# A change to a kernel

A Trainium2 kernel in raw Bass. Each change is traced through the code before it is run; then its result is given, and at the end why.

## The inputs

From the reference program:

~~~python
D_MODEL = 1024
BATCH = 1
SEQ = 128
DEPTH = 1
DEC_BATCH = 1
DEC_SEQ = 1024
PAST_LEN = 256
GRID_W = 64
HEAD_DIM = 64
N_HEADS = D_MODEL // HEAD_DIM
N_KV_HEADS = N_HEADS // 4
KV_GROUP = N_HEADS // N_KV_HEADS
ROPE_THETA = 10000.0
Q_BLOCK = 128
R_DK = 128
R_HEADS = D_MODEL // R_DK
R_DV = D_MODEL // R_HEADS
CHUNK = 64
D_FF = 2816
EPS = 1e-6
ATT_W = N_HEADS * HEAD_DIM
KV_W = N_KV_HEADS * HEAD_DIM
REC_K = R_HEADS * R_DK
REC_V = R_HEADS * R_DV
IN_WIDTHS = (ATT_W, KV_W, KV_W, REC_K, REC_K, REC_K, REC_V, REC_V, D_MODEL, D_MODEL)
IN_W = sum(IN_WIDTHS)
IN_SPLITS = tuple(int(s) for s in np.cumsum(IN_WIDTHS)[:-1])
kernel_name = "hybrid_gqa_hgrn2_diffusion_step"
_drawn_inputs = setup_inputs
def setup_inputs(seed: int = 0) -> dict:
    key = jax.random.key(seed)
    ks = jax.random.split(key, 24)
    d = D_MODEL
    def nrm(k, shape, s):
        return jax.random.normal(k, shape, jnp.float32) * s
    return {
        "x_prompt": nrm(ks[0], (BATCH, SEQ, d), 1.0),
        "x_sample": nrm(ks[1], (DEC_BATCH, DEC_SEQ, d), 1.0),
        "c": nrm(ks[2], (DEC_BATCH, d), 1.0),
        "cache_k": nrm(ks[3], (DEC_BATCH, DEPTH, PAST_LEN, N_KV_HEADS, HEAD_DIM), 1.0),
        "cache_v": nrm(ks[4], (DEC_BATCH, DEPTH, PAST_LEN, N_KV_HEADS, HEAD_DIM), 1.0),
        "state_hgrn": nrm(ks[5], (DEC_BATCH, DEPTH, 2, R_HEADS, R_DK, R_DV), 0.5),
        "c_ctx": nrm(ks[6], (d,), 1.0),
        "ada_w": nrm(ks[7], (DEPTH, d, 6 * d), 0.5 * d ** -0.5),
        "ada_b": nrm(ks[8], (DEPTH, 6 * d), 0.02),
        "norm1": 1.0 + nrm(ks[9], (DEPTH, d), 0.02),
        "norm2": 1.0 + nrm(ks[10], (DEPTH, d), 0.02),
        "w_in": nrm(ks[11], (DEPTH, d, IN_W), d ** -0.5),
        "q_norm": 1.0 + nrm(ks[12], (DEPTH, HEAD_DIM), 0.02),
        "k_norm": 1.0 + nrm(ks[13], (DEPTH, HEAD_DIM), 0.02),
        "hgrn_lb_logits": nrm(ks[14], (2, DEPTH + 1, REC_K), 0.1),
        "hgrn_norm": 1.0 + nrm(ks[15], (DEPTH, R_DV), 0.02),
        "w_o": nrm(ks[16], (DEPTH, d, d), d ** -0.5),
        "w_up": nrm(ks[17], (DEPTH, d, 2 * D_FF), d ** -0.5),
        "conv_w": nrm(ks[18], (DEPTH, 3, 2 * D_FF), 3 ** -0.5),
        "conv_b": nrm(ks[19], (DEPTH, 2 * D_FF), 0.02),
        "w_down": nrm(ks[20], (DEPTH, D_FF, d), D_FF ** -0.5),
        "final_norm": 1.0 + nrm(ks[21], (d,), 0.02),
    }
def setup_inputs(seed=0):
    import zlib
    import numpy as np
    out = dict(_drawn_inputs(seed))
    spreads = {}
    factors = {'cache_k': 8.0,
     'cache_v': 8.0,
     'state_hgrn': 8.0,
     'norm1': 2.889,
     'norm2': 8.0,
     'q_norm': 8.0,
     'k_norm': 7.841,
     'hgrn_norm': 8.0,
     'conv_b': 8.0,
     'final_norm': 7.484}
    for name, (base, spread) in spreads.items():
        noise = np.random.default_rng([zlib.crc32(name.encode()), seed]).standard_normal(out[name].shape)
        drawn = base * np.exp(spread * noise) if base else spread * noise
        out[name] = __import__('jax').numpy.asarray(drawn.astype(out[name].dtype))
    for name, factor in factors.items():
        out[name] = (out[name] * factor).astype(out[name].dtype)
    return out
~~~

## The kernel

This version passes the check below. Parts that the changes do not touch are left out, as marked.

~~~python
from contextlib import ExitStack
import concourse.bass as bass
from concourse import mybir
F32 = mybir.dt.float32
F32R = mybir.dt.float32r
BF16 = mybir.dt.bfloat16
ALU = mybir.AluOpType
ACT = mybir.ActivationFunctionType
LN_EXP = "natural_log_exp_and_others"
AX_X = mybir.AxisListType.X
P = 128
D = 1024
KC = D // P
T_CTX, T_LAT = 128, 1024
T = T_CTX + T_LAT
NT = T // P
G = 384
NG = T // G
HEAD = 64
NKV, GQ = 4, 4
# ... lines 21 to 24 left out
RH = 8
D_FF = 2816
FB = D_FF // P
# ... lines 28 to 33 left out
        self.eng, self.sem, self.base, self.n = eng, sem, base, 0
# ... lines 35 to 46 left out
def build(nc, a, outs):
    y_prompt, y_sample, out_k, out_v, out_state = outs
    rec_dram = nc.dram_tensor("rec_scratch", (RH, P, T), F32, kind="Internal").ap()
    mix_dram = nc.dram_tensor("mix_scratch", (KC, P, T), F32, kind="Internal").ap()
    w_in = a["w_in"][0].rearrange("(k p) (b c) -> b p k c", p=P, c=P)
    w_in64 = a["w_in"][0].rearrange("(k p) (b c) -> b p k c", p=P, c=HEAD)
    w_o = a["w_o"][0].rearrange("(k p) (b c) -> b p k c", p=P, c=P)
    w_up = a["w_up"][0].rearrange("(k p) (b c) -> b p k c", p=P, c=P)
    w_down = a["w_down"][0].rearrange("(f p) (j c) -> f p j c", p=P, c=P)
    with ExitStack() as ctx:
        def sb(name, shape, dt=F32, c=ctx):
            return c.enter_context(nc.sbuf_tensor(name, shape, dt))
        def pb(name, shape, dt=F32, c=ctx):
            return c.enter_context(nc.psum_tensor(name, shape, dt))
        sems = []
        def sem(name):
            sems.append(nc.alloc_semaphore(name))
            return sems[-1]
        HH = sb("act_hi", [P, KC, T], F32R)
        HL = sb("act_lo", [P, KC, T], F32R)
        ident = sb("ident", [P, P])
        ones = sb("ones", [P, P])
        CW = sb("conv_t", [P, 4, 2 * FB])
        MOD = sb("mod", [P, 48, 2])
        A1 = sb("a1", [P, KC, 2])
        A2 = sb("a2", [P, KC, 2])
# ... lines 73 to 76 left out
        W = (sb("w_raw", [P, 2, KC, P]), sb("w_hi", [P, 3, KC, P], F32R), sb("w_lo", [P, 3, KC, P], F32R))
        phase0(nc, a, sb, pb, sem, W, w_in, (B_RQ, B_RFF, B_RFB), HH, HL, ident, ones, CW, MOD, A1, A2, lb, lb1, lb1n, rgain)
        spent = sems[:]
        phase1(nc, a, sem, W, w_in64, HH, HL, ident, ones, lb, lb1, lb1n, rgain, w_in, rec_dram, out_state, spent)
        for done in spent:
            nc.release_semaphore(done)
        phase2(nc, a, sem, W, w_o, HH, HL, ident, w_in, w_in64, rec_dram, mix_dram, out_k, out_v)
        X1 = sb("resid_t", [P, KC, T])
        phase3(nc, a, sem, W, HH, HL, MOD, CW, A2, X1, w_o, w_up, w_down, ident, ones, y_prompt, y_sample)
def phase0(nc, a, sb_, pb_, sem, W, w_in, first_units, HH, HL, ident, ones, CW, MOD, A1, A2, lb, lb1, lb1n, rgain):
    with ExitStack() as ctx:
        def sb(name, shape, dt=F32):
            return ctx.enter_context(nc.sbuf_tensor(name, shape, dt))
        WR, WH, WL = W
        NCOL = 12
# ... lines 92 to 116 left out
        w_hi, w_split = sem("w0_hi"), sem("w0_split")
# ... lines 118 to 127 left out
        with nc.Block() as block:
            @block.sync
            def _(sp):
                sp.dma_start(ident[:, :], a["c_ident"]).then_inc(const_in, 16)
# ... lines 132 to 186 left out
            def _(pe):
# ... lines 188 to 200 left out
                def rows(c):
# ... lines 202 to 283 left out
def three_pass(nc, out, w_hi, w_lo, x_hi, x_lo, k, last):
    nc.tensor.matmul(out, w_hi, x_hi, start=(k == 0), stop=False)
    nc.tensor.matmul(out, w_hi, x_lo, start=False, stop=False)
    return nc.tensor.matmul(out, w_lo, x_hi, start=False, stop=last)
# ... lines 288 to 293 left out
def phase1(nc, a, sem, W, w_in64, HH, HL, ident, ones, lb, lb1, lb1n, rgain, w_in, rec_dram, out_state, spent):
    with ExitStack() as ctx:
        def sb(name, shape, dt=F32):
            return ctx.enter_context(nc.sbuf_tensor(name, shape, dt))
        def pb(name, shape):
            return ctx.enter_context(nc.psum_tensor(name, shape, F32))
        WR, WH, WL = W
# ... lines 301 to 306 left out
        RQ, RIT, RG, ZR = sb("rq", [P, T]), sb("ri_t", [P, T]), sb("rg", [P, T]), sb("zr", [P, T])
# ... lines 308 to 321 left out
        w_go, w_hi, w_split = sem("r_w_go"), sem("r_w_hi"), sem("r_w_split")
# ... lines 323 to 327 left out
        a_done, a_out, o_done, o_out = sem("r_a_done"), sem("r_a_out"), sem("r_o_done"), sem("r_o_out")
# ... lines 329 to 334 left out
        UNITS = (B_RQ, B_RFF, B_RFB, B_RI, B_ZR, B_RG)
        NU = len(UNITS)
        PG = NU * NG
        U_RQ, U_RFF, U_RFB, U_RI, U_ZR, U_RG = range(NU)
# ... lines 339 to 347 left out
        with nc.Block() as block:
            @block.sync
            def _(sp):
                sp.dma_start(M2[:, :], a["c_mask"]).then_inc(m_in, 16)
                def load(h, u):
                    sp.wait_ge(w_split, h * NU + (u - 2 + 1 + C_SPLIT))
                    sp.dma_start(WR[:, u % 2], w_in[h + UNITS[u]]).then_inc(raw_in[u % 2], 16)
# ... lines 355 to 531 left out
            def _(act):
                act.sem_inc(proj_out, C_OUT)
                def evacuate(h, u, g, dst, func):
                    n = NG * u + g
                    act.wait_ge(proj_done, h * PG + (n + 1 + C_PROJ))
                    nc.scalar.activation(dst[:, g * G:(g + 1) * G], proj[:, n % 2, 0:G], func).then_inc(proj_out, 1)
                def keys_values(r, j):
                    act.wait_ge(t_done, r * NT + j + 2)
                    nc.scalar.activation(TK[:, j].rearrange("p a b -> p (a b)"), t_bank(j)[:, 0:3 * P], ACT.Copy).then_inc(t_out, 1)
                def zr_gate(r):
                    act.wait_ge(proj_out, r * PG + (NG * U_ZR + NG + C_OUT))
                    nc.scalar.activation(ZR[:, :], ZR[:, :], ACT.Sigmoid).then_inc(zr_sig, 1)
                def out_evacuate(r, j):
                    if j == 0:
                        act.wait_ge(rec_store, r * 16 + 1)
                    act.wait_ge(o_done, r * NT + j + 2)
                    nc.scalar.activation(OT[:, j * P:(j + 1) * P], tps[:, j % 2, 0:P], ACT.Copy).then_inc(o_out, 1)
# ... lines 549 to 563 left out
                def rest_of_units(h, zr_free):
                    gate_logs(h)
                    evacuate(h, U_RI, 1, RIT, ACT.Copy)
                    evacuate(h, U_RI, 2, RIT, ACT.Copy)
                    gate_exps(h, 0)
                    if zr_free is not None:
# ... lines 570 to 577 stand in the diff
                for d in range(2):
                    for g in range(NG):
                        evacuate(0, U_RFF + d, g, SIG[:, d], ACT.Sigmoid)
                evacuate(0, U_RI, 0, RIT, ACT.Copy)
                rest_of_units(0, None)
                for g in range(NG):
                    evacuate(0, U_RG, g, RG, ACT.Silu)
                with act.Fori(0, RH - 1) as r:
                    act.wait_ge(dir_ready, r * 2 + 3)
                    for g in range(NG):
                        evacuate(r + 1, U_RQ, g, RQ, ACT.Silu)
# ... lines 589 to 618 left out
            def _(dve):
                dve.sem_inc(dir_ready, 1)
                dve.sem_inc(rec_ready, 1)
                dve.sem_inc(rec_store, 1)
                dve.sem_inc(st_store, 1)
                dve.sem_inc(ss_done, 1)
# ... lines 625 to 672 left out
                def mask_scores(r):
                    for j in range(NT):
                        dve.wait_ge(a_done, r * NT + j + 1)
                        if j >= 2:
                            dve.wait_ge(o_done, r * NT + j)
# ... lines 678 to 686 left out
                def gate_product(r):
                    dve.wait_ge(zr_sig, r + 1)
                    nc.vector.tensor_tensor(RG[:, :], RG[:, :], ZR[:, :], ALU.mult).then_inc(gate_ok, 1)
# ... lines 690 to 709 left out
                keys_values(r)
                chain_states(r)
                mask_scores(r)
                gate_product(r)
                normalise(r)
def phase2(nc, a, sem, W, w_o, HH, HL, ident, w_in, w_in64, rec_dram, mix_dram, out_k, out_v):
    with ExitStack() as ctx:
        def sb(name, shape, dt=F32):
            return ctx.enter_context(nc.sbuf_tensor(name, shape, dt))
        WR, W_HI, W_LO = W
        WX_HI, WX_LO = sb("w2_hi", [P, KC, P], F32R), sb("w2_lo", [P, KC, P], F32R)
        WH = [W_HI[:, 0], W_HI[:, 1], W_HI[:, 2], WX_HI[:, :, :]]
        WL = [W_LO[:, 0], W_LO[:, 1], W_LO[:, 2], WX_LO[:, :, :]]
# ... lines 723 to 734 left out
        ATT = sb("attn_t", [P, 2, T])
# ... lines 736 to 747 left out
        RR = sb("inv_sum", [HEAD, 512])
        RN = sb("inv_sum_check", [HEAD, 512])
        CK, CV = sb("cache_k_in", [P, 2, HEAD]), sb("cache_v_in", [P, 2, HEAD])
        GN = sb("qk_gain", [P, 5, HEAD])
        EPSB = sb("eps_a", [P, 1])
        ps = ctx.enter_context(nc.psum_tensor("att_ps", [P, 8, 512], F32))
        B_S, B_F, B_X, B_ST, B_PV, B_PROJ = 0, 1, 2, 3, 6, 6
        raw_in = [sem("a_raw_in0"), sem("a_raw_in1")]
        w_hi, w_split = sem("a_w_hi"), sem("a_w_split")
        proj_done, proj_out = sem("a_proj_done"), sem("a_proj_out")
        x_done, x_out = sem("a_x_done"), sem("a_x_out")
        f_done, f_out = sem("a_f_done"), sem("a_f_out")
        s_done, s_out, kh_out = sem("a_s_done"), sem("a_s_out"), sem("a_kh_out")
# ... lines 761 to 763 left out
        v_hi, v_ok = sem("a_v_hi"), sem("a_v_ok")
        st_done, ex_done, lo_done, pv_done = sem("a_st_done"), sem("a_ex_done"), sem("a_lo_done"), sem("a_pv_done")
# ... lines 766 to 771 stand in the diff
        NS = 9
        NSTEP = NKV * NS
        PER_KV = 1 + 10 * (NS - 1)
        SCALE = HEAD ** -0.5
        UNITS = [("g", 0, 0, 3), ("g", 0, 1, 0), ("q", 1, 1, 1), ("q", 1, 2, 2), ("q", 1, 0, 0), ("g", 1, 0, 3)]
        UNITS += [("q", 2, u, u) for u in range(3)] + [("g", 1, 1, 3)] + [("q", 3, u, u) for u in range(3)]
        UNITS += [("g", 2, 0, 3), ("g", 2, 1, 3), ("g", 3, 0, 3), ("g", 3, 1, 0)] + [("o", 0, u, u) for u in range(3)]
        UNIT_AT = {u[:3]: m for m, u in enumerate(UNITS)}
# ... lines 780 to 788 stand in the diff
            return s // NS, s % NS
        def keys(s):
# ... lines 791 to 796 left out
        def tile_of(s):
            kv, n = step_of(s)
            return n + 1 if kv + 1 < NKV and 1 <= n <= 7 else None
# ... lines 800 to 806 stand in the diff
        S_USES = [(("k", 0, g), B_S) for g in range(4)] + [(("c", 0), B_S)]
        PIECES = [(0, 0), (0, 1), (1, 0), (1, 1), (0, 2), (2, 0), (2, 1), (3, 0), (3, 1), (2, 2)]
        NP = len(PIECES)
        PIECES_AT = [(0, 1), (2,), (3, 4), (5,), (6, 7), (8,), (9,), (), (), ()]
        for s in range(NSTEP):
            kv, n = step_of(s)
            if n == 0 and kv + 1 < NKV:
                F_USES += [("t", kv, 0), ("t", kv, 1)]
            if tile_of(s) is not None:
                F_USES.append(("t", kv, tile_of(s)))
            F_USES += [("g", kv, g) for g in gates_of(s)]
            if s + 1 < NSTEP:
# ... lines 819 to 836 left out
        with nc.Block() as block:
            @block.sync
            def _(sp):
# ... lines 840 to 845 left out
                def load(m):
                    kind, kv, u, _ = UNITS[m]
                    dst = WR[:, m % 2]
                    if m >= 2:
                        sp.wait_ge(w_split, m - 1)
                    if kind == "g":
                        sp.dma_start(dst, w_in[kv * 2 + (B_ZA + u)]).then_inc(raw_in[m % 2], 16)
                    elif kind == "o":
                        sp.dma_start(dst, w_o[u]).then_inc(raw_in[m % 2], 16)
                    elif u < 2:
                        sp.dma_start(dst, w_in[kv * 2 + (B_Q + u)]).then_inc(raw_in[m % 2], 16)
                    else:
                        sp.dma_start(dst[:, :, 0:HEAD], w_in64[kv + 2 * B_K]).then_inc(raw_in[m % 2], 16)
                        sp.dma_start(dst[:, :, HEAD:P], w_in64[kv + 2 * B_V]).then_inc(raw_in[m % 2], 16)
# ... lines 860 to 865 left out
                def store_kv(kv):
                    sp.wait_ge(rope_ok, NS * kv + 1)
                    sp.dma_start(out_k[0, 0].rearrange("t h d -> h t d")[kv], QKV[:, 0, 4 * HEAD:5 * HEAD]).then_inc(kv_store, 16)
                    sp.dma_start(out_v[0, 0].rearrange("t h d -> h t d")[kv], QKV[:, 0, 5 * HEAD:6 * HEAD]).then_inc(kv_store, 16)
                def merge(kv):
                    for j in range(2):
                        sp.wait_ge(za_mul, 2 * kv + j + 1)
                        sp.dma_start(ZA[:, j, :], rec_dram[kv * 2 + j]).then_inc(rec_in, 16)
                    for j in range(2):
                        sp.wait_ge(mix_ok, 2 * kv + j + 1)
                        sp.dma_start(mix_dram[kv * 2 + j], ATT[:, j, :]).then_inc(mix_store, 16)
# ... lines 877 to 886 left out
                for m in (7, 8, 9, 10):
                    load(m)
# ... lines 889 to 891 left out
                for m in (11, 12, 13, 14):
                    load(m)
# ... lines 894 to 896 left out
                for m in (15, 16):
                    load(m)
                merge(2)
                sp.wait_ge(mix_store, 32 * (NKV - 1))
# ... lines 901 to 919 stand in the diff
                newtons = [0]
                def split(m):
# ... lines 922 to 937 left out
                    nc.gpsimd.tensor_copy(WH[slot], WR[:, m % 2]).then_inc(w_hi, 1)
                    pool.wait_ge(w_hi, m + 1)
                    nc.gpsimd.tensor_tensor(WL[slot], WR[:, m % 2], WH[slot].bitcast(F32), ALU.subtract).then_inc(w_split, 1)
# ... lines 941 to 967 left out
                def stage_q1(s):
# ... lines 969 to 975 left out
                    nc.gpsimd.tensor_tensor(QS1[:, :, HEAD:P], q, QS1[:, :, 0:HEAD].bitcast(F32), ALU.subtract).then_inc(qs1_ok, 1)
# ... lines 977 to 1003 left out
                def split_mixed(k):
                    pool.wait_ge(mixed_in, 16 * (k + 1))
                    pool.wait_ge(f_done, F_AT["g", NKV - 1, 5] + 1)
                    nc.gpsimd.tensor_copy(HH[:, k, :], MIXED).then_inc(mh_ok, 1)
                    pool.wait_ge(mh_ok, k + 1)
                    nc.gpsimd.tensor_tensor(HL[:, k, :], MIXED, HH[:, k, :].bitcast(F32), ALU.subtract).then_inc(ml_ok, 1)
                def last_mix(c):
                    t0, t1 = LAST_COLS[c]
                    pool.wait_ge(att_ok, NS * (NKV - 1) + t1 // P)
                    if c == 0:
                        pool.wait_ge(za_sig, NKV)
                        pool.wait_ge(last_rec, 32)
                    x, rows = ATT[:, :, t0:t1], slice(2 * (NKV - 1), 2 * NKV)
                    nc.gpsimd.tensor_tensor(x, x, ZA[:, :, t0:t1], ALU.mult).then_inc(lx_mul, 1)
                    pool.wait_ge(lx_mul, c + 1)
                    nc.gpsimd.tensor_tensor(x, x, REC[:, :, t0:t1], ALU.add).then_inc(lx_add, 1)
# ... lines 1020 to 1026 stand in the diff
                    pool.wait_ge(xg_ok, g + 1)
                    if g:
                        pool.wait_ge(rope_ok, 3 * g)
# ... lines 1030 to 1043 left out
                for s in range(NSTEP):
                    kv, n = step_of(s)
                    more = kv + 1 < NKV
# ... lines 1047 to 1056 left out
                    else:
# ... lines 1058 to 1062 left out
                        if n == 1 and more:
# ... lines 1064 to 1066 left out
                    for m in SPLIT_MID.get(s, ()):
# ... lines 1068 to 1070 left out
                    if s + 2 < NSTEP:
                        stage_q2(s + 2)
                    if s in MIXED_AT:
                        split_mixed(MIXED_AT[s])
                    for m in SPLIT_END.get(s, ()):
# ... lines 1076 to 1083 stand in the diff
            def _(pe):
                X, F = ps[:, B_X, :], ps[:, B_F, :]
                def projected(t):
                    if t >= 2:
                        pe.wait_ge(proj_out, t - 1)
                    bank = ps[:, B_PROJ + t % 2, 0:G]
                    token_tile(bank, t, 0, KC).then_inc(proj_done, 1)
                def token_tile(bank, t, k0, k1):
                    cols = slice(t * P, (t + 1) * P)
                    for k in range(k0, k1):
                        nc.tensor.matmul(bank, HH[:, k, cols], W_HI[:, :, k, :], start=(k == 0), stop=False)
                        nc.tensor.matmul(bank, HL[:, k, cols], W_HI[:, :, k, :], start=False, stop=False)
                        m = nc.tensor.matmul(bank, HH[:, k, cols], W_LO[:, :, k, :], start=False, stop=(k == KC - 1))
                    return m
                def tile_part(kv, t, k0, k1):
                    if k0 == 0:
                        if t == 0:
                            pe.wait_ge(w_split, max(UNIT_AT["q", kv + 1, u] for u in range(3)) + 1)
                        pe.wait_ge(f_out, F_AT["t", kv, t])
                    m = token_tile(F[:, 0:G], t, k0, k1)
                    if k1 == KC:
                        m.then_inc(f_done, 1)
# ... lines 1106 to 1111 left out
                def first_gates(n, k0, k1):
                    if k0 == 0:
                        if n % NG == 0:
                            pe.wait_ge(w_split, UNIT_AT["g", 0, n // NG] + 1)
# ... lines 1116 to 1119 left out
                def gate_part(kv, n, k0, k1):
                    if k0 == 0:
                        if n % NG == 0:
                            pe.wait_ge(w_split, UNIT_AT["g", kv, n // NG] + 1)
                        pe.wait_ge(f_out, F_AT["g", kv, n])
                    m = gate_group(F[:, 0:G], kv, n, k0, k1)
                    if k1 == KC:
                        m.then_inc(f_done, 1)
                def key_transposes(kv, g):
                    pe.wait_ge(s_out, S_FREE["k", kv, g])
# ... lines 1130 to 1173 left out
                def scores_t(s, i):
                    x = chunk(s, i)
                    if i == 0:
                        pe.wait_ge(x_out, X_AT["m", s] + 1)
                        pe.wait_ge(s_out, S_AT["k", s // NS, 0 if s % NS == 0 else 3] + 1)
# ... lines 1179 to 1217 left out
                q_part(1)
                scores_t(0, 0)
                first_gates(5, 6, KC)
# ... lines 1221 to 1238 stand in the diff
                    scores_t(s + 1, 0)
                    fill(1)
                    scores_t(s + 1, 1)
                    fill(1)
                    q_part(s + 2)
                def step(s):
                    kv, n = step_of(s)
                    t, gates = tile_of(s), gates_of(s)
                    more = kv + 1 < NKV
                    for i in range(10):
# ... lines 1249 to 1268 left out
                        else:
                            if more and i == 0:
                                key_transposes(kv + 1, 0)
                            if more and i == 2:
                                context_scores(s + 1)
                            if more and i in (4, 6, 8):
                                key_transposes(kv + 1, i // 2 - 1)
                            weighted(s, i)
                            if more and i == 5:
                                q_max_part(s + 1)
                            if more and i == 8:
                                scores_t(s + 1, 0)
                    if s + 2 < NSTEP:
                        q_part(s + 2)
                for s in range(NSTEP):
                    if s % NS == 0:
# ... lines 1285 to 1290 stand in the diff
                def norm_ln(c0, c1):
                    act.wait_ge(ss_ok, norms[0] + 1)
# ... lines 1293 to 1297 left out
                def projected_out(t):
                    act.wait_ge(proj_done, t + 1)
                    nc.scalar.activation(QKV[:, t, :], ps[:, B_PROJ + t % 2, 0:G], ACT.Copy).then_inc(proj_out, 1)
# ... lines 1301 to 1305 left out
                def first_gate_out(n):
                    act.wait_ge(proj_done, NT + n + 1)
                    u, g = divmod(n, NG)
                    nc.scalar.activation(ZA[:, u, g * G:(g + 1) * G], ps[:, B_PROJ + (NT + n) % 2, 0:G], ACT.Copy).then_inc(proj_out, 1)
                def gate_out(kv, n):
                    act.wait_ge(f_done, F_AT["g", kv, n] + 1)
                    act.wait_ge(mix_ok, 2 * kv)
                    u, g = divmod(n, NG)
                    nc.scalar.activation(ZA[:, u, g * G:(g + 1) * G], ps[:, B_F, 0:G], ACT.Copy).then_inc(f_out, 1)
                def tile_out(kv, t):
# ... lines 1316 to 1322 left out
                    nc.scalar.activation(R1[:, t % 2], ps[:, B_F, 0:QK], ACT.Square).then_inc(sq_ok, 1)
                    nc.scalar.activation(QKV[:, t, :], ps[:, B_F, 0:G], ACT.Copy).then_inc(f_out, 1)
                def keys_out(kv, g):
                    act.wait_ge(s_done, S_AT["k", kv, g] + 1)
                    w = len(key_group(g)) * P
                    nc.scalar.activation(KH[:, 3 * g * P:3 * g * P + w], ps[:, B_S, 0:w], ACT.Copy).then_inc(kh_out, 1)
                def q_out(s):
# ... lines 1330 to 1332 left out
                    nc.scalar.activation(QT1[:, s % 2, :], ps[:, B_X, :], ACT.Copy).then_inc(x_out, 1)
                def q_max_out(s):
# ... lines 1335 to 1337 left out
                    nc.scalar.activation(QT2[:, s % 2, :], ps[0:HEAD + 1, B_X, :], ACT.Copy).then_inc(x_out, 1)
# ... lines 1339 to 1354 left out
                def gate_sigmoid(kv):
                    act.wait_ge(f_out if kv else proj_out, F_AT["g", kv, 5] + 1 if kv else NT + 6)
# ... lines 1357 to 1389 left out
                def context_step(s):
                    kv = s // NS
                    go = kv + 1 < NKV
# ... lines 1393 to 1397 left out
                    if go:
                        tile_out(kv, 0)
                    q_max_out(s + 1)
                    if go:
# ... lines 1402 to 1405 left out
                    if go:
                        tile_out(kv, 1)
                    q_out(s + 2)
                def step(s):
# ... lines 1410 to 1416 stand in the diff
                        if t is not None and i == 4:
# ... lines 1418 to 1423 stand in the diff
                            q_max_out(s + 1)
                        if n == 8 and more:
# ... lines 1426 to 1458 left out
                for c in (2, 3):
                    t0, t1 = LAST_COLS[c]
                    act.wait_ge(lv_add, c - 1)
                    nc.scalar.activation(HH[:, 2 * (NKV - 1):2 * NKV, t0:t1], ATT[:, :, t0:t1], ACT.Copy).then_inc(lv_hi, 1)
            @block.vector
            def _(dve):
# ... lines 1465 to 1571 left out
                def context_step(s):
                    kv = s // NS
                    go = kv + 1 < NKV
# ... lines 1575 to 1589 left out
                def step(s):
                    kv, n = step_of(s)
                    t = tile_of(s)
                    more = kv + 1 < NKV
# ... lines 1594 to 1646 left out
                def last_mix(c):
                    t0, t1 = LAST_COLS[c]
                    dve.wait_ge(att_ok, NS * (NKV - 1) + t1 // P)
                    if c == 2:
                        dve.wait_ge(za_sig, NKV)
                        dve.wait_ge(last_rec, 32)
                    x = ATT[:, :, t0:t1]
                    nc.vector.tensor_tensor(x, x, ZA[:, :, t0:t1], ALU.mult).then_inc(lv_mul, 1)
                    dve.wait_ge(lv_mul, c - 1)
                    nc.vector.tensor_tensor(x, x, REC[:, :, t0:t1], ALU.add).then_inc(lv_add, 1)
                def last_low(c):
                    t0, t1 = LAST_COLS[c]
                    rows = slice(2 * (NKV - 1), 2 * NKV)
                    dve.wait_ge(lv_hi, c - 1)
                    nc.vector.tensor_tensor(HL[:, rows, t0:t1], ATT[:, :, t0:t1], HH[:, rows, t0:t1].bitcast(F32), ALU.subtract)
                s = NSTEP - 1
                last_mix(2)
# ... lines 1664 to 1666 left out
                dve.wait_ge(r_ref, 2 * s + 1)
                nc.vector.tensor_tensor(RR[:, :], RR[:, :], RN[:, :], ALU.mult).then_inc(r_ref, 1)
                normalise(s)
                last_mix(3)
                last_low(2)
                last_low(3)
def phase3(nc, a, sem, W, HH, HL, MOD, CW, A2, X1, w_o, w_up, w_down, ident, ones, y_prompt, y_sample):
    with ExitStack() as ctx:
        def sb(name, shape, dt=F32):
            return ctx.enter_context(nc.sbuf_tensor(name, shape, dt))
        W_RAW, WH, WL = W
        WX_RAW = sb("w3_raw", [P, KC, P])
        WR = [W_RAW[:, 0], W_RAW[:, 1], WX_RAW[:, :, :]]
        with ExitStack() as early:
            BIG = early.enter_context(nc.sbuf_tensor("w3_units", [P, 10, KC, P], F32R))
            LN = early.enter_context(nc.sbuf_tensor("norm_ws", [P, 6, G], F32))
# ... lines 1683 to 1685 left out
        GH, GL, GH2, GL2 = (sb(n, [P, T], F32R) for n in ("gated_hi", "gated_lo", "gated_hi2", "gated_lo2"))
        LN_LEFT = sb("norm_ws_left", [P, 6 * G - T])
        SQ, PRE, ACC, RSB = LN[:, 0:2, :], LN[:, 2:4, :], LN[:, 4, :], LN[:, 5, :]
        Y = sb("xy", [P, 3, D])
        SS, RS = sb("ss5", [P, NT]), sb("rs5", [P, NT])
        EPSB = sb("eps5", [P, 1])
        ps = ctx.enter_context(nc.psum_tensor("ffn_ps", [P, 8, 512], F32))
        x_in = [sem(f"o_x_in{i}") for i in range(3)]
        o_raw = [sem(f"o_raw_in{i}") for i in range(3)]
        o_hi, o_split = sem("o_w_hi"), sem("o_w_split")
        xt_done, xt_out = sem("o_xt_done"), sem("o_xt_out")
        o_done, res_ok = sem("o_proj_done"), sem("o_res_ok")
        l_sq, acc_ok, ss_done, ss_sqrt, rs_ok = sem("o_sq_ok"), sem("o_acc_ok"), sem("o_ss_done"), sem("o_ss_sqrt"), sem("o_rs_ok")
        pre_ok, hi_ok, lo_ok = sem("o_pre_ok"), sem("o_hi_ok"), sem("o_lo_ok")
        RING_UP, RING = 3, 5
        up, dn = ps[:, 0:RING_UP, :], ps[:, RING_UP:8, :]
        raw_in = [sem(f"f_raw_in{i}") for i in range(3)]
        w_go, w_hi = sem("f_w_go"), sem("f_w_hi")
        w_split = [sem(f"f_w_split{i}") for i in range(3)]
# ... lines 1705 to 1724 left out
            return out
        TAPS = [len(last_taps(g)) for g in range(NG)]
        def taps_at(s, g):
# ... lines 1728 to 1734 stand in the diff
        with nc.Block() as block:
            @block.sync
            def _(sp):
                def load_x(t):
                    if t >= 3:
                        sp.wait_ge(xt_done, 2 * (t - 2))
                    sp.dma_start(Y[:, t % 3, :], x_rows(t)).then_inc(x_in[t % 3], 16)
                def load_unit(j):
                    if j >= 6:
# ... lines 1744 to 1753 stand in the diff
                for s in range(2):
                    sp.wait_ge(o_split, 4 + s)
                    sp.dma_start(WR[s], w_up[s * FB]).then_inc(raw_in[s], 16)
                for t in range(6, NT):
                    load_x(t)
                sp.wait_ge(o_done, KC * NG)
                sp.dma_start(FN[:, :], a["final_norm"].partition_broadcast(P)).then_inc(fn_in, 16)
                def load(s, f):
                    sp.wait_ge(w_split[s], f + 1)
                    sp.dma_start(WR[s], (w_up[f], w_up[f + FB], w_down[f])[s]).then_inc(raw_in[s], 16)
                with sp.Fori(0, FB - 1) as f:
                    load(0, f + 1)
                    load(1, f + 1)
                    load(2, f)
                load(2, FB - 1)
                for t in range(NT):
                    sp.wait_ge(yc if t < Y_DVE else yd, t + 1 if t < Y_DVE else t - Y_DVE + 1)
                    sp.dma_start(y_prompt[0] if t == 0 else y_sample[0, (t - 1) * P:t * P, :], Y[:, t % 3, :]).then_inc(st[t % 3], 16)
                for i in range(3):
                    sp.wait_ge(st[i], 16 * (NT // 3))
            @block.gpsimd
            def _(pool):
# ... lines 1776 to 1782 stand in the diff
                def split_first(s):
                    pool.wait_ge(raw_in[s], 16)
                    pool.wait_ge(o_done, 2 * KC + s + 1)
                    nc.gpsimd.tensor_copy(WH[:, s], WR[s]).then_inc(w_hi, 1)
                    pool.wait_ge(w_hi, s + 1)
                    nc.gpsimd.tensor_tensor(WL[:, s], WR[s], WH[:, s].bitcast(F32), ALU.subtract).then_inc(w_split[s], 1)
# ... lines 1789 to 1805 left out
                def split(s, f, n):
# ... lines 1807 to 1811 left out
                    pool.sem_inc(w_go, 1)
                    nc.gpsimd.tensor_copy(WH[:, s], WR[s]).then_inc(w_hi, 1)
                    pool.wait_ge(w_hi, n)
                    nc.gpsimd.tensor_tensor(WL[:, s], WR[s], WH[:, s].bitcast(F32), ALU.subtract).then_inc(w_split[s], 1)
# ... lines 1816 to 1821 left out
                nc.gpsimd.tensor_copy(WH[:, 0], WR[2]).then_inc(w_hi, 1)
                pool.wait_ge(w_hi, 3 * FB)
                nc.gpsimd.tensor_tensor(WL[:, 0], WR[2], WH[:, 0].bitcast(F32), ALU.subtract).then_inc(w_split[2], 1)
                pool.wait_ge(fn_in, 16)
                for t in range(Y_DVE):
                    pool.wait_ge(ys, t + 1)
                    nc.gpsimd.tensor_tensor(Y[:, t % 3, :], Y[:, t % 3, :], FN[:, :], ALU.mult).then_inc(yc, 1)
            @block.tensor
            def _(pe):
                pe.sem_inc(up_done, C_UP)
                pe.sem_inc(dn_done, 1)
                def up_part(f):
                    for s in range(2):
                        pe.wait_ge(w_split[s], f + 2)
                        for g in range(NG):
                            n = NG * s + g
                            pe.wait_ge(up_out, f * 6 + (n - RING_UP + 1 + C_UO))
# ... lines 1839 to 1842 left out
                def up_by_group(f, groups):
                    for n, (s, g) in enumerate(LAST):
                        pe.wait_ge(w_split[s], f + 2)
                        pe.wait_ge(up_out, f * 6 + (n - RING_UP + 1 + C_UO))
                        c0, c1 = groups[g], groups[g + 1]
                        for k in range(KC):
                            m = three_pass(nc, up[:, n % RING_UP, 0:c1 - c0], WH[:, s, k], WL[:, s, k],
                                           HH[:, k, c0:c1], HL[:, k, c0:c1], k, k == KC - 1)
                        m.then_inc(up_done, 1)
                def down_part(f):
                    pe.wait_ge(w_split[2], f + 2)
                    pe.wait_ge(gl_ok, f + 2)
                    for j in range(KC):
                        for g in range(NG):
                            n = NG * j + g
                            before = n - RING if n >= RING else max(m for m in range(ND) if m % RING == n) - ND
                            pe.wait_ge(dn_out, f * ND + (before + 1 + C_DN))
                            three_pass(nc, dn[:, n % RING, 0:G], WH[:, 2, j], WL[:, 2, j],
# ... lines 1861 to 1866 stand in the diff
                        pe.wait_ge(res_ok, n - 3)
                    for k in range(KC):
                        m = three_pass(nc, ps[:, B_OUT + n % 4, 0:G], OH[j][:, k], OL[j][:, k],
                                       HH[:, k, g * G:(g + 1) * G], HL[:, k, g * G:(g + 1) * G], k, k == KC - 1)
                    m.then_inc(o_done, 1)
                def x_tile(t):
                    pe.wait_ge(x_in[t % 3], 16 * (t // 3 + 1))
                    for q in range(2):
                        n = 2 * t + q
# ... lines 1876 to 1882 stand in the diff
                    if g:
                        pe.wait_ge(ss_sqrt, g)
                    nc.tensor.matmul(ps[:, B_SS, 0:G], ones[:, :], ACC, start=True, stop=True).then_inc(ss_done, 1)
# ... lines 1886 to 1893 left out
                            square_sums(g - 1)
                pe.wait_ge(xt_out, 2 * NT)
# ... lines 1896 to 1901 stand in the diff
                        m = three_pass(nc, up[:, n % RING_UP, 0:G], WH[:, s, k], WL[:, s, k],
                                       HH[:, k, g * G:(g + 1) * G], HL[:, k, g * G:(g + 1) * G], k, k == KC - 1)
# ... lines 1904 to 1906 left out
                pe.wait_ge(res_ok, KC * NG)
# ... lines 1908 to 1932 left out
                pe.wait_ge(w_split[2], FB)
                pe.wait_ge(gl_ok, FB)
                for n in range(ND + 2):
# ... lines 1936 to 1938 left out
                    if n >= 2:
                        if n == 2:
                            pe.wait_ge(w_split[2], FB + 1)
# ... lines 1942 to 1949 left out
            def _(act):
                act.sem_inc(up_out, C_UO)
# ... lines 1952 to 1958 stand in the diff
                        act.wait_ge(ss_done, g)
                    if j == 1 and g:
# ... lines 1961 to 1963 left out
                    nc.scalar.activation(SQ[:, j % 2, :] if j else ACC, X1[:, j, g * G:(g + 1) * G], ACT.Square).then_inc(l_sq, 1)
                def root_mean(g):
                    act.wait_ge(ss_done, g + 1)
                    nc.scalar.activation(RSB, ps[:, B_SS, 0:G], ACT.Sqrt, scale=1.0 / D, bias=EPSB[:, 0:1]).then_inc(ss_sqrt, 1)
# ... lines 1968 to 1991 left out
                for n, (s, g) in enumerate(FIRST):
# ... lines 1993 to 1995 left out
                    nc.scalar.activation(C[:, s, cols], up[:, n % RING_UP, 0:G], ACT.Identity,
                                         scale=CW[:, 1, s * FB:s * FB + 1], bias=CW[:, 3, s * FB:s * FB + 1]).then_inc(up_out, 1)
# ... lines 1998 to 2000 left out
                nc.scalar.activation(GH[:, :], GF[:, :], ACT.Copy).then_inc(gh_ok, 1)
                with act.Fori(1, FB - 1) as f:
                    for s in range(2):
                        act.wait_ge(g_ok, f + 1)
                        for g in range(NG):
# ... lines 2006 to 2011 left out
                            nc.scalar.activation(C[:, s, cols], up[:, n % RING_UP, 0:G], ACT.Identity, scale=tap, bias=bias).then_inc(up_out, 1)
# ... lines 2013 to 2211 left out
def kernel(**inputs):
# ... lines 2213 to 2222 left out
    outs = [nc.dram_tensor(f"out_{i}", s, F32, kind="ExternalOutput").ap() for i, s in enumerate(_OUTS)]
# ... lines 2224 to 2226 left out
~~~

## The check

Each version is built for the chip and then run in the instruction-level simulator with its race detector on. The run must end, and the outputs must be finite and agree with the reference within bounds. A version can fail by a data race, a semaphore race, a deadlock, NaN or inf, wrong values, a read of memory that it has not written, or a refusal by the build. The simulator fills memory that was never written with NaN and refuses most reads of bytes that still belong to an earlier tile.

## Change 1, to the kernel above

~~~diff
--- before.py
+++ after.py
@@ -570,8 +570,8 @@
                         act.wait_ge(gate_ok, zr_free)
                     evacuate(h, U_ZR, 0, ZR, ACT.Copy)
                     evacuate(h, U_ZR, 1, ZR, ACT.Copy)
+                    evacuate(h, U_ZR, 2, ZR, ACT.Copy)
                     gate_exps(h, 1)
-                    evacuate(h, U_ZR, 2, ZR, ACT.Copy)
                 for g in range(NG):
                     evacuate(0, U_RQ, g, RQ, ACT.Silu)
                 act.wait_ge(zero_ok, 3)
@@ -766,6 +766,7 @@
         r_ln, r_est, r_chk, r_ref, att_ok = sem("a_r_ln"), sem("a_r_est"), sem("a_r_chk"), sem("a_r_ref"), sem("a_att_ok")
         za_sig, za_mul, rec_in, mix_ok, mix_store = sem("a_za_sig"), sem("a_za_mul"), sem("a_rec_in"), sem("a_mix_ok"), sem("a_mix_store")
         mixed_in, mh_ok, ml_ok, last_rec = sem("a_mixed_in"), sem("a_mixed_hi"), sem("a_mixed_lo"), sem("a_last_rec")
+        lx_lo, pre_in = sem("a_lx_lo"), sem("a_pre_in")
         lx_mul, lx_add, lx_hi, lv_mul, lv_add, lv_hi = (sem("a_lx_mul"), sem("a_lx_add"), sem("a_lx_hi"),
                                                         sem("a_lv_mul"), sem("a_lv_add"), sem("a_lv_hi"))
         ck_in, cv_in, kv_store, const_in, set_ok = sem("a_ck_in"), sem("a_cv_in"), sem("a_kv_store"), sem("a_const_in"), sem("a_set_ok")
@@ -780,9 +781,9 @@
         LANDED = []
         for m, u in enumerate(UNITS):
             LANDED.append((LANDED[m - 2] if m >= 2 else 0) + (32 if u[0] == "q" and u[2] == 2 else 16))
-        MIXED_AT = {32: 0, 33: 2, 34: 4}
+        MIXED_AT = {31: 0, 32: 2, 33: 4}
         SPLIT_MID = {8: (7,), 17: (11,)}
-        SPLIT_END = {3: (5,), 7: (6,), 8: (8,), 13: (9,), 16: (10,), 17: (12,), 19: (13,), 22: (14,), 26: (15,), 28: (16,), 32: (17,), 33: (18,), 34: (19,)}
+        SPLIT_END = {3: (5,), 7: (6,), 8: (8,), 13: (9,), 16: (10,), 17: (12,), 19: (13,), 22: (14,), 26: (15,), 27: (16,), 31: (17,), 32: (18,), 33: (19,)}
         def gate_slot(kv, u):
             return UNITS[UNIT_AT["g", kv, u]][3]
         def step_of(s):
@@ -800,7 +801,7 @@
         def gates_of(s):
             kv, n = step_of(s)
             if kv + 1 == NKV:
-                return (2 * n - 4, 2 * n - 3) if 2 <= n <= 4 else ()
+                return {0: (0,), 1: (1,), 2: (2, 3), 3: (4, 5)}.get(n, ())
             return (n - 2,) if kv >= 1 and 2 <= n <= 7 else ()
         LAST_COLS = [(0, G), (G, 2 * G), (2 * G, 8 * P), (8 * P, T)]
         X_USES, F_USES = [("q", 0), ("m", 0), ("q", 1)], []
@@ -901,19 +902,25 @@
                 def load_mixed(k):
                     sp.wait_ge(ml_ok if k else rope_ok, k if k else NS * NKV)
                     sp.dma_start(MIXED, mix_dram[k]).then_inc(mixed_in, 16)
+                def load_ahead(j):
+                    sp.wait_ge(w_split, UNIT_AT["o", 0, j - 2] + 1)
+                    sp.dma_start(WR[:, j - 3], w_o[j]).then_inc(pre_in, 16)
                 load(17)
                 load_mixed(0)
                 load_mixed(1)
                 load(18)
                 load_mixed(2)
                 load_mixed(3)
+                load(19)
+                load_mixed(4)
+                load_ahead(3)
+                load_mixed(5)
                 sp.wait_ge(qs2_ok, NSTEP)
                 sp.wait_ge(kv_store, 32 * NKV)
                 for j in range(2):
                     sp.dma_start(REC[:, j, :], rec_dram[2 * (NKV - 1) + j]).then_inc(last_rec, 16)
-                load(19)
-                load_mixed(4)
-                load_mixed(5)
+                load_ahead(4)
+                sp.wait_ge(pre_in, 32)
                 sp.wait_ge(kv_store, 32 * NKV)
             @block.gpsimd
             def _(pool):
@@ -1020,7 +1027,7 @@
                     pool.wait_ge(lx_add, c + 1)
                     nc.gpsimd.tensor_copy(HH[:, rows, t0:t1], x).then_inc(lx_hi, 1)
                     pool.wait_ge(lx_hi, c + 1)
-                    nc.gpsimd.tensor_tensor(HL[:, rows, t0:t1], x, HH[:, rows, t0:t1].bitcast(F32), ALU.subtract)
+                    nc.gpsimd.tensor_tensor(HL[:, rows, t0:t1], x, HH[:, rows, t0:t1].bitcast(F32), ALU.subtract).then_inc(lx_lo, 1)
                 split(0)
                 for g in range(3):
                     newton(0, 15)
@@ -1076,8 +1083,9 @@
                         split(m)
                     if s in MIXED_AT:
                         split_mixed(MIXED_AT[s] + 1)
-                    if s >= NSTEP - 2:
-                        last_mix(s - NSTEP + 2)
+                    if s == NSTEP - 2:
+                        last_mix(0)
+                        last_mix(1)
                     if late:
                         stage_values(kv + 1, 1)
             @block.tensor
@@ -1221,18 +1229,20 @@
                 def context_step(s):
                     kv = s // NS
                     go = kv + 1 < NKV
-                    units = [(t, k) for t in range(2) for k in range(KC)] if go else []
+                    units = [(t, k) for t in range(2) for k in range(KC)] if go else [(0, k) for k in range(KC)]
                     def fill(count):
                         for t, k in units[:count]:
-                            tile_part(kv, t, k, k + 1)
+                            if go:
+                                tile_part(kv, t, k, k + 1)
+                            else:
+                                gate_part(kv, t, k, k + 1)
                         del units[:count]
                     for p in range(NP):
                         max_piece(s + 1, p)
+                        if go or p >= 3:
+                            fill(1)
                         if p == 7:
-                            fill(1)
                             weighted(s, 0)
-                        else:
-                            fill(1)
                     fill(2)
                     q_max_part(s + 1)
                     fill(2)
@@ -1285,6 +1295,14 @@
                         context_step(s)
                     else:
                         step(s)
+                pe.wait_ge(ml_ok, 2 * (NKV - 1))
+                pe.wait_ge(lx_lo, 1)
+                pe.wait_ge(s_out, len(S_USES))
+                pe.wait_ge(f_out, len(F_USES))
+                for j in range(2):
+                    pe.wait_ge(w_split, UNIT_AT["o", 0, j] + 1)
+                    for k in range(KC):
+                        three_pass(nc, ps[:, j, 0:G], WH[j][:, k], WL[j][:, k], HH[:, k, 0:G], HL[:, k, 0:G], k, k == KC - 1)
             @block.scalar
             def _(act):
                 norms = [0]
@@ -1410,7 +1428,7 @@
                     kv, n = step_of(s)
                     t, gates = tile_of(s), gates_of(s)
                     more = kv + 1 < NKV
-                    if s == NSTEP - 4:
+                    if s == NSTEP - 5:
                         gate_sigmoid(NKV - 1)
                         nc.scalar.preload_act_table_set(LN_EXP)
                     for i in range(10):
@@ -1418,6 +1436,8 @@
                             tile_out(kv, t)
                         if len(gates) == 2 and i == 4:
                             gate_out(kv, gates[0])
+                        if not more and n == 1 and i == 4:
+                            gate_out(kv, 0)
                         if gates and i == 9:
                             gate_out(kv, gates[-1])
                         if n < 8 and i == 8:
@@ -1728,7 +1748,7 @@
             return 8 * F + sum(2 * TAPS[i] for i in range(g)) + (s + 1) * TAPS[g]
         OH = [WH[:, 0], WH[:, 1], WH[:, 2]] + [BIG[:, i] for i in range(5)]
         OL = [WL[:, 0], WL[:, 1], WL[:, 2]] + [BIG[:, 5 + i] for i in range(5)]
-        B_SS, B_OUT = 3, 4
+        B_SS, B_OUT, B_XT = 7, 0, 4
         FIRST = [(0, 0), (0, 1), (1, 0), (1, 1), (0, 2), (1, 2)]
         def x_rows(t):
             return a["x_prompt"][0] if t == 0 else a["x_sample"][0, (t - 1) * P:t * P, :]
@@ -1744,10 +1764,10 @@
                         sp.wait_ge(o_split, j - 5)
                     sp.dma_start(WR[j % 3], w_o[j]).then_inc(o_raw[j % 3], 16)
                 load_x(0)
-                load_unit(3)
+                load_unit(5)
                 load_x(1)
                 load_x(2)
-                for j in range(4, KC):
+                for j in range(6, KC):
                     load_unit(j)
                 for t in range(3, 6):
                     load_x(t)
@@ -1776,7 +1796,8 @@
                 for s in w_split:
                     pool.sem_inc(s, 1)
                 def split_unit(j):
-                    pool.wait_ge(o_raw[j % 3], 16 * (1 if j < 6 else 2))
+                    if j >= 5:
+                        pool.wait_ge(o_raw[j % 3], 16)
                     nc.gpsimd.tensor_copy(OH[j], WR[j % 3]).then_inc(o_hi, 1)
                     pool.wait_ge(o_hi, j - 2)
                     nc.gpsimd.tensor_tensor(OL[j], WR[j % 3], OH[j].bitcast(F32), ALU.subtract).then_inc(o_split, 1)
@@ -1861,6 +1882,9 @@
                                        GH[:, g * G:(g + 1) * G], GL[:, g * G:(g + 1) * G], 0, True).then_inc(dn_done, 1)
                 def out_group(g, j):
                     n = KC * g + j
+                    if n < 2:
+                        pe.sem_inc(o_done, 1)
+                        return
                     if g == 0 and j >= 3:
                         pe.wait_ge(o_split, j - 2)
                     if n >= 4:
@@ -1876,7 +1900,7 @@
                         if n >= 3:
                             pe.wait_ge(xt_out, n - 2)
                         for i in range(4):
-                            m = nc.tensor.transpose(ps[:, n % 3, i * P:(i + 1) * P], Y[:, t % 3, (4 * q + i) * P:(4 * q + i + 1) * P], ident[:, :])
+                            m = nc.tensor.transpose(ps[:, B_XT + n % 3, i * P:(i + 1) * P], Y[:, t % 3, (4 * q + i) * P:(4 * q + i + 1) * P], ident[:, :])
                         m.then_inc(xt_done, 1)
                 def square_sums(g):
                     pe.wait_ge(acc_ok, (KC - 1) * (g + 1))
@@ -1896,6 +1920,8 @@
                 for n, (s, g) in enumerate(FIRST):
                     pe.wait_ge(w_split[s], 2)
                     pe.wait_ge(lo_ok, KC * (g + 1))
+                    if n < RING_UP:
+                        pe.wait_ge(res_ok, KC * NG - 3 + n)
                     if n >= RING_UP:
                         pe.wait_ge(up_out, n - RING_UP + 1 + C_UO)
                     for k in range(KC):
@@ -1952,7 +1978,7 @@
                 def x_out(n):
                     t, q = divmod(n, 2)
                     act.wait_ge(xt_done, n + 1)
-                    nc.scalar.activation(X1[:, 4 * q:4 * q + 4, t * P:(t + 1) * P], ps[:, n % 3, :].rearrange("p (j c) -> p j c", j=4), ACT.Copy).then_inc(xt_out, 1)
+                    nc.scalar.activation(X1[:, 4 * q:4 * q + 4, t * P:(t + 1) * P], ps[:, B_XT + n % 3, :].rearrange("p (j c) -> p j c", j=4), ACT.Copy).then_inc(xt_out, 1)
                 def square(g, j):
                     act.wait_ge(res_ok, KC * g + j + 1)
                     if j == 0 and g:
~~~

### Trace

1. The hunks, in order.
- Phase 1 ACT: `evacuate(h, U_ZR, 2, ...)` moves before `gate_exps(h, 1)`; `proj`, `ZR`, `proj_out`.
- Phase 2 names: new semaphores `lx_lo`, `pre_in`.
- `MIXED_AT` becomes 31..33; splits of units 16..19 move one step earlier.
- `gates_of` for kv 3: gates at s=27, 28, 29 (two), 30 (two); bank 1.
- SP: `load_ahead` for w_o[3], w_o[4] into WR 0 and 1; the REC loads move later.
- Pool: `lx_lo` increment; `last_mix(0)` and `last_mix(1)` both at s=34.
- PE: gate 0 of kv 3 fills context step 27; output groups 0 and 1 go to banks 0 and 1 at the end of phase 2.
- ACT: gate 0 evacuated at s=28, i=4; sigmoid at s=31.
- Phase 3: banks `B_SS` 7, `B_OUT` 0, `B_XT` 4; units 3, 4 no longer loaded; groups 0, 1 only increment `o_done`; new `res_ok` waits.

2. Phase 1. ZR group 2 has n = 3*4+2 = 14. `evacuate` waits `proj_done` for 15 groups. Ring order stays 12, 13, 14, then RG 15, so `proj_out` keeps its meaning. The ZR reuse wait, `act.wait_ge(gate_ok, zr_free)`, is still ahead of all three writes. Could PE need `gate_exps(h, 1)` before group 14? PE's loop is omitted. Bank n%2 is released by group 12, which was already evacuated before the exps; nothing printed makes a cycle.

3. Unit indices. UNITS gives g30=15, g31=16, o0=17, o1=18, o2=19. Slots are 3, 0, 0, 1, 2. Unit 10 (slot 0) serves kv 3's tiles, the last being tile 8 at s=25; split(16) at s=27 comes later. Gates 3..5 use slot 0 at s=29 and 30; split(17) at s=31 comes later. The slot waits inside `split` are omitted, but each moved split keeps its distance from gates 3..5. Unit 15 stays at s=26, before its new first use at s=27, and `gate_part` waits `w_split` 16.

4. Does `SPLIT_END` run in context step 27? It stands at loop-body indentation, not inside the `else`, so context steps reach it as printed.

5. F bank. F_USES is built from `gates_of(s)` in step order, giving g0 at 27, g1 at 28, g2 and g3 at 29, g4 and g5 at 30. PE's fills at p=3..9 issue seven k parts, and the following `fill(2)` issues the eighth, whose m increments `f_done`. At s=28 ACT evacuates gate 0 at i=4 and gate 1 at i=9. Would PE start gate 1 before ACT reaches i=4, stopping the score chunks? Placement is omitted in PE's `step`. ACT's printed pattern (tile or first gate at 4, last gate at 9) implies halves, and a single gate is the second half's. This is a remaining risk, not a shown cycle.

6. `gate_out(3, 0)` waits `mix_ok` 6, as it writes ZA. Earlier this wait was first met at s=29. The producers of `mix_ok` for kv 2 are omitted; they need attention 26, the gates of kv 2 and a rec DMA through `merge(2)`, which precedes the later loads on SP. No printed edge leads from ACT after s=28 i=4 back to them. The wait also protects ZA from overwriting before the merge. Sigmoid at s=31 follows gate 5's evacuation at s=30 i=9.

7. SP against Pool. load(17) needs `w_split` 16. load_mixed(1) needs `ml_ok` 1, met in s=31. load(18) needs 17; mixed(2) and mixed(3) need `ml_ok` 2 and 3; load(19) needs 18, from s=31. mixed(4) needs `ml_ok` 4, at the end of s=32. load_ahead(3) needs `w_split` 19, also from s=32. mixed(5) needs `ml_ok` 5, which split_mixed(4) supplies at s=33 before Pool asks for mixed 5. Then `qs2_ok` 36 comes from `stage_q2(35)`, which Pool runs in s=33 ahead of the mixed splits. REC arrives for `last_mix(0)` in s=34. There is no cycle.

8. WAR in WR: unit 18 is in WR slot 0, and w_o[3] waits 19. Unit 19 is in slot 1, and w_o[4] waits `w_split` 20. `pre_in` 32 is the full total of both DMAs, which the Trainium skill's DMA page requires for knowing that data has landed.

9. Pool's `last_mix(1)` waits `att_ok` 27+6=33, meaning steps up to 32. Pool has no q staging left after s=33, so PE and DVE are not shown to need Pool's s=35 for that count. Split_mixed's overwriting of HH waits for gate 5's `f_done`, so no gate reads altered rows.

10. The early matmuls read HH and HL columns 0..383. Rows 0..5 are covered by `ml_ok` 6. Rows 6 and 7 are covered by `lx_lo` 1, whose HL instruction follows the `lx_hi` wait. Later writes start at column 384 (Pool) or 768 (ACT, DVE), so they are disjoint. Weights are covered by `w_split` 18 and 19. Operands are F32R with an output of 384 fp32, 1536 bytes, inside one 2 KiB bank.

11. Banks 0 and 1 still being read? `s_out` must equal len(S_USES) and `f_out` len(F_USES). `scores_t` waits `S_AT[...] + 1` on `s_out`, so it counts uses in list order; `f_out` likewise. Key evacuation increments `kh_out`, yet the consumer of KH that raises `s_out` is omitted. Other banks begin at 2. Bank conflict between engines is therefore excluded by the full counts, on the printed naming. The first matmul of each group has start at k=0, so old sums are discarded.

12. Phase 3 reads these banks as `ffn_ps`. Both PSUM tensors are [P, 8, 512], all 16 KiB, so indices 0 and 1 are the same physical banks. Does anything write them between? Transposes now use 4, 5, 6; SS uses 7; groups 2 and 3 use banks 2 and 3. Group 4 is the first to overwrite bank 0 and waits `res_ok` 1. The data was written, so it is not NaN. The last three_pass has no increment; the Block end orders it, the same boundary that DVE's unincremented `last_low` HL write crosses. Ownership by name remains a small doubt: phase 3 itself uses LN after its context is closed and its space reused, so raw handles address bytes physically.

13. `pe.sem_inc(o_done, 1)` for n=0, 1 is a sequencer increment. The PSUM page warns that such an increment can run ahead of matmuls still in flight. Here the matmuls it stands for ended in the previous Block. The first engine-attached `o_done` increment is n=2 and comes after, so counts are in order. `split_first` waiting 17+s still covers n=16+s.

14. Units: split_unit(3) and (4) read WR 0 and 1, loaded in phase 2. Unit 5 goes to WX_RAW. Unit 6 waits `o_split` 1 and unit 7 waits 2. `o_raw[2]`, `[0]`, `[1]` each receive one 16, matching the wait. The later w_up loads wait `o_split` 4 and 5, the splits of units 6 and 7.

15. Up banks 0..2 after output: groups 20, 21, 22 lie in banks 0, 1, 2. The waits are 24-3+n = 21, 22, 23, exactly those residual reads. Group 23 is in bank 3, which dn covers after `res_ok` 24. Bank 7's last SS read precedes `lo_ok` 24, required by FIRST's g=2. Transpose banks are free by `xt_out` 2*NT. The residual reader is omitted; `B_OUT` is a shared name.

16. The riskiest access is phase 3's residual read of banks 0 and 1 filled in phase 2, closed by the Block end and by `B_XT`, 4 moving the transposes away. Next come the hidden placement of gate 1 and the `mix_ok` producers, where a deadlock would be possible but is not shown. The forecast is a pass.

Verdict before the run: it passes the check (chance of passing: 76 in 100).

### Result

The version read memory that it had not written, or went out of bounds.

~~~text
RuntimeError: Attempt to read data for psum tensor ffn_ps (id: 10) accessed memory that's potentially conflicting with
  - att_ps (line 753, 
~~~

## Trying a fix

Step 12 raised ownership by name and set it aside. The cut message names `ffn_ps` as the tensor read; line 753 belongs to `att_ps`, phase 2's allocation. The added `three_pass` calls at the end of phase 2 write output groups 0 and 1 into banks 0 and 1 through `att_ps`. Phase 3 then allocates `ffn_ps` on the same 16 KiB, and `out_group` now returns for `n < 2` without writing. The first residual read, likely on DVE, therefore reads `ffn_ps` bytes that still belong to `att_ps`. A repair can keep one PSUM tensor live from those matmuls to that read. Allocating it in `build` after phase 1 does so, since each phase already takes all eight banks. The other carried data, in `W`, `HH` and `HL`, already lives in tensors of `build`.

~~~diff
--- before.py
+++ after.py
@@ -81,7 +81,8 @@
         for done in spent:
             nc.release_semaphore(done)
-        phase2(nc, a, sem, W, w_o, HH, HL, ident, w_in, w_in64, rec_dram, mix_dram, out_k, out_v)
+        ps = pb("att_ffn_ps", [P, 8, 512])
+        phase2(nc, a, sem, W, w_o, HH, HL, ident, w_in, w_in64, rec_dram, mix_dram, out_k, out_v, ps)
         X1 = sb("resid_t", [P, KC, T])
-        phase3(nc, a, sem, W, HH, HL, MOD, CW, A2, X1, w_o, w_up, w_down, ident, ones, y_prompt, y_sample)
+        phase3(nc, a, sem, W, HH, HL, MOD, CW, A2, X1, w_o, w_up, w_down, ident, ones, y_prompt, y_sample, ps)
 def phase0(nc, a, sb_, pb_, sem, W, w_in, first_units, HH, HL, ident, ones, CW, MOD, A1, A2, lb, lb1, lb1n, rgain):
     with ExitStack() as ctx:
@@ -713,5 +714,5 @@
                 gate_product(r)
                 normalise(r)
-def phase2(nc, a, sem, W, w_o, HH, HL, ident, w_in, w_in64, rec_dram, mix_dram, out_k, out_v):
+def phase2(nc, a, sem, W, w_o, HH, HL, ident, w_in, w_in64, rec_dram, mix_dram, out_k, out_v, ps):
     with ExitStack() as ctx:
         def sb(name, shape, dt=F32):
@@ -751,5 +752,4 @@
         GN = sb("qk_gain", [P, 5, HEAD])
         EPSB = sb("eps_a", [P, 1])
-        ps = ctx.enter_context(nc.psum_tensor("att_ps", [P, 8, 512], F32))
         B_S, B_F, B_X, B_ST, B_PV, B_PROJ = 0, 1, 2, 3, 6, 6
         raw_in = [sem("a_raw_in0"), sem("a_raw_in1")]
@@ -1691,5 +1691,5 @@
                 last_low(2)
                 last_low(3)
-def phase3(nc, a, sem, W, HH, HL, MOD, CW, A2, X1, w_o, w_up, w_down, ident, ones, y_prompt, y_sample):
+def phase3(nc, a, sem, W, HH, HL, MOD, CW, A2, X1, w_o, w_up, w_down, ident, ones, y_prompt, y_sample, ps):
     with ExitStack() as ctx:
         def sb(name, shape, dt=F32):
@@ -1710,5 +1710,4 @@
         SS, RS = sb("ss5", [P, NT]), sb("rs5", [P, NT])
         EPSB = sb("eps5", [P, 1])
-        ps = ctx.enter_context(nc.psum_tensor("ffn_ps", [P, 8, 512], F32))
         x_in = [sem(f"o_x_in{i}") for i in range(3)]
         o_raw = [sem(f"o_raw_in{i}") for i in range(3)]
~~~

Both phases now address the same tensor, so the residual reads of groups 0 and 1 find bytes that this tensor owns and that the early matmuls wrote. The PSUM total stays at eight banks, and phase 1 has released its tensors before the allocation. The run had already reached phase 3. What remains is a second fault behind the stop: a race over the early matmuls, or an ordering slip in phase 3's moved banks. A pass is likely. Chance of passing: 86 in 100.

The patched version passed the check.

The pass confirms that one tensor spanning both phases ends the refused read, and no second fault showed behind it. The patch only quiets the ownership check: the tensor's name and lifetime change, while banks, instructions and waits stay, so a chip would do the same work in both versions. No part of the change is given up. "each phase already takes all eight banks" is shown for phases 2 and 3; phase 1's PSUM lines are left out, and naming DVE as the reader is a guess at left-out lines. The patched version was not run on a chip.

## Why change 1 failed

The rule is the check's own: it refuses most reads of bytes that still belong to an earlier tile, whatever the order of the accesses. Before the change, `out_group` computed all the output groups in phase 3, so each bank was written through the tensor that the residual step read.

On a chip only the checker objects. Each tensor is 16 KiB per partition, all of PSUM, so the addresses agree, and the PSUM page says nothing resets the data within a process. PE's later transposes complete after these matmuls, by the TensorE page's program order. The failing version was not run on a chip.

The trace in hindsight. Step 12 went wrong. It reached the exact place, noted that both PSUM tensors are `[P, 8, 512]`, and then reduced the name change to "a small doubt" because "raw handles address bytes physically". That answers what silicon holds, while the check states separately that it refuses most reads of bytes belonging to an earlier tile.

The LN precedent does not fit either. LN's printed uses are through views made from LN itself (`SQ`, `PRE`, `ACC`, `RSB`), so it shows no data written under one tensor and read under another.

Step 16 ranked this access as the riskiest but closed it with the Block end and `B_XT`. Those settle order and overwriting, and leave ownership open. The hidden gate placement and the `mix_ok` producers, named there as possible deadlocks, are the same in the patched version, which passed the check.

To carry over. When a change leaves a result in on-chip memory for a later phase, check that the reader uses the same live tensor as the writer, because equal physical addresses under a newly allocated name do not satisfy this simulator's ownership check.
